# A change to a kernel

A Trainium2 kernel in raw Bass. Each change is traced through the code before it is run; then its result is given, and at the end why.

## The inputs

From the reference program:

~~~python
D_MODEL = 1024
BATCH = 1
SEQ = 512
DEPTH = 2
GRID_W = 64
CTX_LEN = 256
N_MOD = 6
LN_EPS = 1e-6
DEEPNORM_ALPHA = (2 * DEPTH) ** 0.25
DEEPNORM_BETA = (8 * DEPTH) ** -0.25
MLA_HEADS = 8
MLA_Q_RANK = 384
MLA_KV_RANK = 256
MLA_NOPE = 64
MLA_ROPE = 32
MLA_V = 64
MLA_SCALE = (MLA_NOPE + MLA_ROPE) ** -0.5
ROPE_BASE = 10000.0
ATTN_BLOCK = 128
GLA_HEADS = 4
GLA_DK = 64
GLA_DV = 128
GLA_GATE_RANK = 16
GLA_TAU = 16.0
GLA_CHUNK = 64
EV_WIDTHS = (MLA_Q_RANK, MLA_KV_RANK, MLA_ROPE,
             GLA_HEADS * GLA_DK, GLA_HEADS * GLA_DK, GLA_HEADS * GLA_DV, GLA_HEADS * GLA_DV,
             GLA_GATE_RANK, GLA_GATE_RANK)
EV_SPLITS = tuple(sum(EV_WIDTHS[:i + 1]) for i in range(len(EV_WIDTHS) - 1))
EV_IN = sum(EV_WIDTHS)
MIX_OUT = MLA_HEADS * MLA_V + GLA_HEADS * GLA_DV
RG_WIDTH = 1280
RG_BLOCKS = 10
RG_BW = RG_WIDTH // RG_BLOCKS
RG_CONV = 4
RG_CONV_LEFT = 2
RG_C = 8.0
PEER_HEADS = 8
PEER_NK = 128
PEER_N = PEER_NK * PEER_NK
PEER_TOPK = 16
~~~

The reference program's inputs, by name, type and shape:

~~~text
x: float32 [1, 512, 1024]
c: float32 [1, 1024]
ctx: float32 [1, 256, 1024]
c_ctx: float32 [1024]
mod_w: float32 [2, 1024, 6144]
mod_b: float32 [2, 6144]
ln_g: float32 [2, 2, 1024]
ln_b: float32 [2, 2, 1024]
ev_w_in: float32 [1, 1024, 2240]
ev_q_norm: float32 [1, 384]
ev_kv_norm: float32 [1, 256]
ev_w_uq: float32 [1, 384, 768]
ev_w_ukv: float32 [1, 256, 1024]
ev_gla_wa2: float32 [1, 2, 16, 256]
ev_gla_ba: float32 [1, 2, 256]
ev_gla_norm: float32 [1, 512]
ev_w_out: float32 [1, 1024, 1024]
od_w_in: float32 [1, 1024, 2560]
od_conv_w: float32 [1, 4, 1280]
od_conv_b: float32 [1, 1280]
od_gate_w: float32 [1, 2, 2, 10, 128, 128]
od_gate_b: float32 [1, 2, 2, 1280]
od_lambda: float32 [1, 2, 1280]
od_w_out: float32 [1, 1280, 1024]
peer_wq: float32 [2, 1024, 2048]
peer_k1: float32 [2, 128, 128]
peer_k2: float32 [2, 128, 128]
peer_u: float32 [2, 16384, 1024]
peer_v: float32 [2, 16384, 1024]
~~~

## The kernel

This version passes the check below. Parts that the changes do not touch are left out, as marked.

~~~python
from contextlib import ExitStack, contextmanager
from itertools import count
import itertools
import numpy as np
import concourse.bass as bass
from concourse import mybir
F32 = mybir.dt.float32
F16 = mybir.dt.float16
I32 = mybir.dt.int32
U32 = mybir.dt.uint32
ALU = mybir.AluOpType
ACT = mybir.ActivationFunctionType
AX = mybir.AxisListType
P = 128
D = 1024
KD = D // P
SEQ, CTX = 512, 256
TOK = CTX + SEQ
TILES = TOK // P
# ... lines 20 to 25 left out
HEADS, Q_RANK, KV_RANK, NOPE, ROPE, V_DIM = 8, 384, 256, 64, 32, 64
# ... lines 27 to 38 left out
def signals(nc, *names):
# ... lines 40 to 43 left out
    sems = [nc.alloc_semaphore(f"{n}_{stage}") for n in names]
# ... lines 45 to 65 left out
def modulation_vectors(nc, io, mods, ones, cond, H, ident):
    with ExitStack() as c:
        sb = lambda n, s: c.enter_context(nc.sbuf_tensor(n, s, F32))
# ... lines 69 to 71 left out
        with signals(nc, "cond_in", "bias_in", "silu_done", "prod", "added", "stored", "rows_in",
                     *[f"w_in{j}" for j in range(FIRST)]) as sems:
            cond_in, bias_in, silu_done, prod, added, stored, rows_in = sems[:7]
# ... lines 75 to 113 left out
def modulate_columns(nc, mods, H, hh, hl, ident, layer, shift, first_tile, tag):
    o_sh, o_sc = (layer * N_MOD + shift) * D, (layer * N_MOD + shift + 1) * D
    tiles = list(range(first_tile, TILES))
    with ExitStack() as c:
# ... lines 118 to 120 left out
        with signals(nc, "vec_in", "scaled", "modulated", "turned", "high_done", "low_done") as (
                vec_in, scaled, modulated, turned, high_done, low_done):
            with nc.Block() as block:
# ... lines 124 to 157 left out
                def _(act):
                    for i, t in enumerate(tiles):
                        act.wait_ge(turned, i + 1)
                        nc.scalar.activation(hh[:, :, i * P:i * P + P], pt[i % 2][:, :, :], ACT.Copy).then_inc(high_done, 1)
def three_products(high, low, by_high, by_low):
    return (high, by_high), (high, by_low), (low, by_high)
class TableSplit:
# ... lines 165 to 173 left out
    def store(self, sp, i):
# ... lines 175 to 185 left out
    def high(self, act, i):
# ... lines 187 to 190 left out
        self.nc.scalar.activation(self.cut[b][:, 0, :], self.raw[r], ACT.Copy).then_inc(self.high_made, 1)
# ... lines 192 to 210 left out
def project_l0(nc, io, hh, hl, PT, V, parts):
    with ExitStack() as c:
        sb = lambda n, s, d=F32: c.enter_context(nc.sbuf_tensor(n, s, d))
# ... lines 214 to 220 left out
        ps = [c.enter_context(nc.psum_tensor(f"pps{j}", [P, 1024], F32)) for j in range(2)]
        pv = [c.enter_context(nc.psum_tensor(f"ppv{j}", [P, 512], F32)) for j in range(2)]
        with signals(nc, "wv_in", "wv_high", "wv_cut", "v_prod", "v_copied", "w_in0", "w_in1", "w_cut", "prod", "copied",
# ... lines 224 to 228 left out
            with nc.Block() as block:
# ... lines 230 to 245 left out
                def _(pool):
# ... lines 247 to 251 left out
                    with pool.Fori(1, N_PROJ // 2) as it:
                        step.base, step.n = it * 2 - 1, 0
                        for j in range(2):
                            pool.wait_ge(w_in[j], it * 16 + 16)
                            pool.wait_ge(prod, it * 2 + (j + 1))
# ... lines 257 to 259 left out
                def _(pe):
                    pe.sem_inc(prod, 2)
                    with pe.Fori(0, N_PROJ // 2) as it:
                        for j in range(2):
# ... lines 264 to 270 left out
                            last.then_inc(prod, 1)
# ... lines 272 to 281 left out
                def _(act):
                    act.sem_inc(copied, 2)
                    for j in range(2):
                        act.wait_ge(w_in[j], 16)
                        nc.scalar.activation(wh[j][:, :, :], w[j][:, :, :], ACT.Copy).then_inc(w_high, 1)
                    act.dma_start(wv[:, :, :], io["ev_w_v"]).then_inc(wv_in, 16)
                    for x, group in enumerate(groups):
                        if 1 <= x <= N_PROJ:
                            act.wait_ge(prod, x + 2)
                            nc.scalar.activation(PT[:, x - 1, :], ps[(x - 1) % 2][:, 0:TOK], ACT.Copy).then_inc(copied, 1)
# ... lines 292 to 311 left out
def latent_norms(nc, io, PT, ones, ident):
    with ExitStack() as c:
        sb = lambda n, s: c.enter_context(nc.sbuf_tensor(n, s, F32))
# ... lines 315 to 324 left out
        with signals(nc, "ln_in", "squared", "summed", "rooted", "placed", "spread", "own", "eps_set") as (
                ln_in, squared, summed, rooted, placed, spread, own, eps_set):
            with nc.Block() as block:
# ... lines 328 to 332 left out
                def _(pe):
                    for j, (k0, k1) in enumerate(groups):
                        pe.wait_ge(squared, j + 1)
# ... lines 336 to 346 left out
                def _(act):
                    act.wait_ge(eps_set, 1)
                    for j, rank in enumerate((Q_RANK, KV_RANK)):
                        act.wait_ge(summed, j + 1)
                        nc.scalar.activation(roots[:, j * TILES:j * TILES + TILES], sums[j][:, :], ACT.Sqrt, scale=1.0 / rank,
                                             bias=eps[:, :]).then_inc(rooted, 1)
                @block.vector
                def _(dve):
                    step = InOrder(dve, own)
                    nc.vector.memset(eps[:, :], EPS).then_inc(eps_set, 1)
                    for k0, k1 in groups:
                        nc.vector.tensor_tensor(sq[:, k0:k1, :], PT[:, k0:k1, :], PT[:, k0:k1, :], ALU.mult).then_inc(squared, 1)
# ... lines 359 to 375 left out
def attention(nc, io, PT, MIX, ident, halves, HS, parts):
    PAIRS = HEADS // 2
    STEPS = HEADS * TILES
    W_Q, W_K = 3 * P, 2 * NOPE
    with ExitStack() as c:
        sb = lambda n, s: c.enter_context(nc.sbuf_tensor(n, s, F32))
# ... lines 382 to 394 left out
        ps = lambda n, s: c.enter_context(nc.psum_tensor(n, s, F32))
        A = [ps(f"at_A{j}", [P, 1024]) for j in range(2)]
        T = ps("at_T", [P, 1024])
# ... lines 398 to 404 left out
        with signals(nc, *names) as (cs_in, wv_in, w_in0, w_in1, q_done, k_done, v_done, q_copied, k_copied, v_copied, roped, score, maxed,
# ... lines 406 to 414 left out
            with nc.Block() as block:
# ... lines 416 to 433 left out
                def _(pe):
# ... lines 435 to 461 left out
                    def scores(n):
                        h, i = place(n)
                        if n >= 2:
                            pe.wait_ge(exped, n - 1)
# ... lines 466 to 469 left out
                    def turn(n):
# ... lines 471 to 475 left out
                        last.then_inc(turned, 1)
# ... lines 477 to 509 left out
                def _(act):
                    for g in range(PAIRS):
                        for s in range(2):
                            h = 2 * g + s
                            act.wait_ge(q_done, h + 1)
                            nc.scalar.activation(q[0:64, h, :], A[s][0:64, 0:TOK], ACT.Copy).then_inc(q_copied, 1)
                        act.wait_ge(k_done, g + 1)
                        for s in range(2):
                            nc.scalar.activation(k[2 * g + s][0:64, :], T[64 * s:64 * s + 64, 0:TOK], ACT.Copy).then_inc(k_copied, 1)
                        for t in range(2 * g, min(2 * g + 2, TILES)):
                            act.wait_ge(v_done, t + 1)
                            nc.scalar.activation(v[:, :, t, :], C[t % 2][:, :].rearrange("p (h d) -> p h d", d=V_DIM), ACT.Copy).then_inc(v_copied, 1)
                    act.wait_ge(roped, HEADS)
                    for n in range(STEPS + 1):
                        if n < STEPS:
                            act.wait_ge(maxed, n + 1)
                            if n >= 2:
                                act.wait_ge(turned, n - 1)
                            nc.scalar.activation(prob[n % 2][:, 0:keys(n)], A[n % 2][:, 0:keys(n)], ACT.Exp, scale=MLA_SCALE,
                                                 bias=small[:, n % 2, 1:2], accum_out=small[:, n % 2, 2:3]).then_inc(exped, 1)
                        if n >= 1:
                            o = n - 1
                            act.wait_ge(turned, o + 1)
                            if o >= 4:
                                act.wait_ge(av_done, o // 2 - 1)
                            nc.scalar.activation(probT[o % 4][:, 0:keys(o)], T[:, 0:keys(o)], ACT.Copy).then_inc(pt_copied, 1)
# ... lines 536 to 538 left out
                def _(dve):
# ... lines 540 to 549 left out
                    for n in range(STEPS + 3):
                        if 1 <= n <= STEPS:
                            e = n - 1
                            dve.wait_ge(exped, e + 1)
# ... lines 554 to 574 left out
def gla_decays(nc, io, mods, cond, HS, halves, PT, p, g):
    LIM = 80.0 * TAU
    with ExitStack() as c:
        sb = lambda n, s: c.enter_context(nc.sbuf_tensor(f"{n}{p}", s, F32))
# ... lines 579 to 598 left out
        with signals(nc, "loaded", "reset_set", "z_prod", "z_read", "logs", "mid_diff", "cum_done", "total_diff", "exp_done",
# ... lines 600 to 603 left out
            with nc.Block() as block:
# ... lines 605 to 641 left out
                def _(act):
                    step = InOrder(act, aown)
                    for d in range(2):
                        act.wait_ge(z_prod, d + 1)
                        nc.scalar.activation(z[:, d, :], Z[d][:, 0:TOK], ACT.Identity, bias=ba[:, p, d:d + 1]).then_inc(z_read, 1)
# ... lines 647 to 649 left out
                    nc.scalar.activation(az[:, :, :], az[:, :, :], ACT.Ln, bias=1.0).then_inc(logs, 1)
                    act.wait_ge(mid_diff, 1)
                    nc.scalar.activation(ex[:, :, :], z[:, :, :], ACT.Exp, scale=1.0 / TAU).then_inc(exp_done, 1)
                    act.wait_ge(ex_used, 2)
                    nc.scalar.activation(ex[:, :, :], z[:, :, :], ACT.Exp, scale=-1.0 / TAU).then_inc(exp_done, 1)
                    act.wait_ge(ex_used, 3)
                    nc.scalar.activation(ex[:, :, :], cum[:, :, :], ACT.Exp, scale=1.0 / TAU).then_inc(exp_done, 1)
                    act.wait_ge(ex_used, 5)
                    act.wait_ge(total_diff, 1)
                    nc.scalar.activation(ex[:, :, :], az[:, :, :], ACT.Exp, scale=1.0 / TAU).then_inc(exp_done, 1)
# ... lines 660 to 700 left out
def gla_states(nc, V, ident, p, g):
    with ExitStack() as c:
        kwr = c.enter_context(nc.sbuf_tensor(f"g_kwr{p}", [P, 2, TILES, P], F32))
        T = c.enter_context(nc.psum_tensor(f"g_T{p}", [P, 2, 4, P], F32))
        U = [c.enter_context(nc.psum_tensor(f"g_U{j}{p}", [P, 4, GDV], F32)) for j in range(4)]
        slot = lambda ch: U[2 * (ch % 2) + (ch // 2) // 4][:, (ch // 2) % 4, :]
        kw, S, dec = g["kw"], g["S"], g["dec"]
        with signals(nc, "turned", "copied", "update_done", "state_done", "own") as (turned, copied, update_done, state_done, own):
            with nc.Block() as block:
                @block.tensor
                def _(pe):
                    for d in range(2):
# ... lines 713 to 716 left out
                        last.then_inc(turned, 1)
# ... lines 718 to 729 left out
                def _(act):
                    for d in range(2):
                        act.wait_ge(turned, d + 1)
                        nc.scalar.activation(kwr[:, d, 0:4, :], T[:, 0, :, :], ACT.Copy).then_inc(copied, 1)
                        nc.scalar.activation(kwr[:, d, 4:6, :], T[:, 1, 0:2, :], ACT.Copy).then_inc(copied, 1)
# ... lines 735 to 746 left out
def gla_outputs(nc, io, V, MIX, keep, p, g, parts):
    with ExitStack() as c:
        SC = [[c.enter_context(nc.psum_tensor(f"g_SC{b}{d}{p}", [P, P], F32)) for d in range(2)] for b in range(2)]
        O = [c.enter_context(nc.psum_tensor(f"g_O{b}{p}", [P, P], F32)) for b in range(2)]
        qe, ke, qs, S, sc = g["qe"], g["ke"], g["qs"], g["S"], g["sc"]
        count = len(SPLIT_OUTPUTS)
        with signals(nc, "score", "kept", "out_done", "out_copied") as (score, kept, out_done, out_copied), \
                table_split(nc, io, parts, SPLIT_FIRST[2 + p], f"go{p}") as rows:
            with nc.Block() as block:
# ... lines 756 to 799 left out
                def _(act):
                    for n in range(2 * TILES):
                        h, t = divmod(n, TILES)
                        act.wait_ge(out_done, n + 1)
                        nc.scalar.activation(MIX[:, 4 + 2 * p + h, t * P:t * P + P], O[n % 2][:, :], ACT.Copy).then_inc(out_copied, 1)
                        if n in SPLIT_OUTPUTS:
                            rows.high(act, SPLIT_OUTPUTS.index(n))
def gla_norm_gate(nc, io, mods, PT, MIX, ones, ident, early):
    with ExitStack() as c:
        sb = lambda n, s: c.enter_context(nc.sbuf_tensor(n, s, F32))
# ... lines 810 to 815 left out
        with signals(nc, "loaded", "eps_set", "squared", "summed", "rooted", "gated", "weighed", "placed", "spread", "own") as (
                loaded, eps_set, squared, summed, rooted, gated, weighed, placed, spread, own):
            with nc.Block() as block:
# ... lines 819 to 825 left out
                def _(pe):
                    for h in range(GH):
                        pe.wait_ge(squared, h + 1)
# ... lines 829 to 837 left out
                def _(act):
                    for h in range(GH):
                        nc.scalar.activation(sq[:, h, :], MIX[:, 4 + h, :], ACT.Square).then_inc(squared, 1)
# ... lines 841 to 843 left out
                    nc.scalar.activation(roots[:, :], sums, ACT.Sqrt, scale=1.0 / GDV, bias=eps[:, :]).then_inc(rooted, 1)
# ... lines 845 to 865 left out
        sb = lambda n, s, d=F32: c.enter_context(nc.sbuf_tensor(n, s, d))
# ... lines 867 to 872 left out
             "S": sb("g_S", [P, 2, CHUNKS, GDV]),
# ... lines 874 to 905 left out
def project_and_norm(nc, io, mods, H, src, w_name, tiles, layer, which, tag, after=None, out=None, later=None, early={}, parts=None):
# ... lines 907 to 912 left out
    with ExitStack() as c:
        sb = lambda n, s: c.enter_context(nc.sbuf_tensor(f"{tag}_{n}", s, F32))
# ... lines 915 to 924 left out
        ps = [c.enter_context(nc.psum_tensor(f"{tag}_ps{j}", [P, D], F32)) for j in range(2)]
# ... lines 926 to 934 left out
        with signals(nc, "mvec_in", "shifting", "modulated", "turned", "high_done", "low_done", "vec_in", "prod", "read", "var_done", "rooted", "eps_set", "normed", "own", "stored",
# ... lines 936 to 941 left out
            with nc.Block() as block:
# ... lines 943 to 972 left out
                def _(pe):
                    def product(i):
                        if i >= 2:
                            pe.wait_ge(read, i - 1)
# ... lines 977 to 982 left out
                        last.then_inc(prod, 1)
                    def turn(i):
# ... lines 985 to 989 left out
                        last.then_inc(turned, 1)
# ... lines 991 to 1010 left out
                def _(act):
                    def high(i):
                        act.wait_ge(turned, i + 1)
                        nc.scalar.activation(hh[:, :, i * P:i * P + P], pt[i % 2][:, :, :], ACT.Copy).then_inc(high_done, 1)
                    act.wait_ge(eps_set, 1)
                    for i in range(n + 3):
                        if i < n:
                            act.wait_ge(var_done, i + 1)
                            nc.scalar.activation(mv[:, i % YB, 2:3], mv[:, i % YB, 1:2], ACT.Sqrt, bias=eps[:, :]).then_inc(rooted, 1)
# ... lines 1020 to 1024 left out
                def _(dve):
# ... lines 1026 to 1028 left out
                    def gather(i):
# ... lines 1030 to 1032 left out
                        if w_name:
                            dve.wait_ge(prod, i + 1)
# ... lines 1035 to 1037 left out
                        nc.vector.tensor_tensor(yi[:, :], f, vec[1 if t < CTX_TILES else 0][:, :], ALU.mult).then_inc(read, 1)
                        dve.wait_ge(read, i + 1)
# ... lines 1040 to 1044 left out
                    def scale(i):
# ... lines 1046 to 1051 left out
                    def modulate(i):
# ... lines 1053 to 1057 left out
                        if i >= 2:
                            dve.wait_ge(turned, i - 1)
# ... lines 1060 to 1072 left out
                    for i in range(n + 3):
                        if i < n:
                            gather(i)
                        if 1 <= i <= n:
                            scale(i - 1)
# ... lines 1078 to 1100 left out
def table_ring(nc, layer):
    with ExitStack() as c:
        ring = lambda n, d: [c.enter_context(nc.sbuf_tensor(f"ca_{n}{b}{layer}", [P, KD, P], d)) for b in range(RING)]
        ur, uh, ul = ring("ur", F32), ring("uh", F16), ring("ul", F16)
# ... lines 1105 to 1109 left out
def split_ring(nc, layer):
    with ExitStack() as c:
        us = [c.enter_context(nc.sbuf_tensor(f"ca_us{b}{layer}", [P, 2, KD, P], F16)) for b in range(SPLIT_RING)]
        yield SplitRing(us, c.enter_context(signals(nc, *[f"u_in{b}" for b in range(SPLIT_RING)])))
def peer_scores(nc, io, hh, hl, scores, layer, first_tile, ring, parts):
# ... lines 1115 to 1118 left out
    with ExitStack() as c:
        w = [c.enter_context(nc.sbuf_tensor(f"sc_w{j}{layer}", [P, KD, P], F32)) for j in range(2)]
        wh = [c.enter_context(nc.sbuf_tensor(f"sc_wh{j}{layer}", [P, KD, P], F16)) for j in range(2)]
        wl = [c.enter_context(nc.sbuf_tensor(f"sc_wl{j}{layer}", [P, KD, P], F16)) for j in range(2)]
# ... lines 1123 to 1127 left out
        S = [c.enter_context(nc.psum_tensor(f"sc_S{j}{layer}", [P, 8, P], F32)) for j in range(2)]
        with signals(nc, "keys_in", "w_in0", "w_in1", "q_prod", "q_copied", "s_prod", "s_copied", "stored0", "stored1",
                     "w_cut", "pown", "w_high") as (keys_in, w_in0, w_in1, q_prod, q_copied, s_prod, s_copied, stored0, stored1, w_cut, pown, w_high):
# ... lines 1131 to 1135 left out
            with nc.Block() as block:
# ... lines 1137 to 1158 left out
                def _(pool):
                    step = InOrder(pool, pown)
# ... lines 1161 to 1192 left out
                def _(act):
# ... lines 1194 to 1196 left out
                    for j in range(2):
                        act.wait_ge(w_in[j], 16)
                        nc.scalar.activation(wh[j][:, :, :], w[j][:, :, :], ACT.Copy).then_inc(w_high, 1)
                    for it in range(N // 2):
                        for j in range(2):
                            act.wait_ge(q_prod, it * 2 + (j + 3))
                            act.wait_ge(s_prod, it * 2 + (j + 1))
                            nc.scalar.activation(qT[j][:, 0:nt * P], Q[j][:, 0:nt * P], ACT.Copy).then_inc(q_copied, 1)
# ... lines 1205 to 1244 left out
def choose_and_activate(nc, io, ident, hh, hl, scores, gates, acts, chosen_rows, chosen_gates, layer, first_tile, kept, u_rows, dots, ring, parts):
# ... lines 1246 to 1251 left out
    B = 8
    STEPS = P // B
    TURNS = 2
    E = STEPS // TURNS
    ahead, beside, midway_at = {4: (11, 15, 9), 3: (17, 19, 12)}[nt]
    ready = parts is not None
    u_in = ring.u_in
    if not ready:
# ... lines 1260 to 1267 left out
    first_dots, by_step, BY_CHOICE = {1: ((24,), [1, 2] * (STEPS // 2), 16), 2: ((20, 26), [3, 3, 2, 3, 2, 3, 2, 3] * (STEPS // 8), 14)}[NG]
    FIRST_DOTS = sum(first_dots)
    upto_step = list(itertools.accumulate(by_step, initial=0))
    BY_STEPS = upto_step[STEPS]
    UG = 4
    BY_TILE = BY_STEPS + BY_CHOICE
    assert tail >= 0 and CT % 2 == 0 and pre % RING == 0 and (ready or CT % RING == 0)
    assert FIRST_DOTS + nt * BY_TILE - BY_CHOICE == SLOTS
    def chunk_of_dot(x):
# ... lines 1277 to 1279 left out
        if r < BY_STEPS:
            step = max(e for e in range(STEPS) if upto_step[e] <= r)
            return pre + ahead + n * CT + beside * (step + 1) // STEPS
        return pre + (n + 1) * CT + ahead * (r - BY_STEPS) // BY_CHOICE
    low_at = lambda x: max(0, (2 * STEPS * x - 2 * STEPS + beside) // (2 * beside))
    with ExitStack() as c:
        sb = lambda n, s, d=F32: c.enter_context(nc.sbuf_tensor(f"ca_{n}{layer}", s, d))
# ... lines 1287 to 1291 left out
        ids = sb("ids", [P, 2, PH, PTOP], F16)
# ... lines 1293 to 1295 left out
        row_f = sb("row_f", [P, PH * PTOP])
        col_f = sb("col_f", [P, 4, PH * PTOP])
        places2 = sb("places2", [P, 2, 2, PH * 8, 2], F16)
        picked = sb("picked", [P, 2 * PH * 8 * PTOP], F16)
        ex = sb("ex", [P, 2, PH, 8])
        sm = sb("sm", [P, PH, 2])
        tick = sb("tick", [1, 1])
        sel = sb("sel", [P, 3, PH * PTOP])
        iota = sb("iota", [P, P], F16)
        cols = sb("cols", [P, 4, P], F16)
        iota32 = sb("iota32", [P, P])
        iota2 = sb("iota2", [P, P, 2], F16)
# ... lines 1308 to 1313 stand in the diff
        hp = c.enter_context(nc.psum_tensor(f"ca_hp{layer}", [P, D], F32))
        G = [c.enter_context(nc.psum_tensor(f"ca_G{j}{layer}", [P, B, P], F32)) for j in range(2)]
# ... lines 1316 to 1325 stand in the diff
                def gates_of(n):
                    done = 0
                    for e in range(STEPS):
                        while done * STEPS < beside * (e + 1):
                            chunk(n, pre + ahead + done)
                            done += 1
                        step_of(n, e)
                def choices_of(n, last):
                    for x in range(ahead):
                        if last is not None:
                            for part in range(PARTS * x // ahead, PARTS * (x + 1) // ahead):
                                store(last, part)
                        chunk(n, pre + x)
                        if x == midway_at:
                            midway(n + NG)
                    choose(n)
                for x in range(pre):
                    chunk(0, x)
                    for g in range(NG):
                        if x == ((5, 15)[g] if NG > 1 else 3 * pre // 4):
                            begin(g)
                        if x == ((7, 18)[g] if NG > 1 else 3 * pre // 4 - 1):
                            midway(g)
                def between(n):
                    begin(n + NG)
                    gates_of(n)
                    choices_of(n + 1, n)
                choices_of(0, None)
                if unrolled:
                    for n in range(nt - 1):
                        between(n)
                else:
                    with eng.Fori(0, nt - 1) as n:
                        between(n)
                gates_of(nt - 1)
                for x in range(PARTS):
                    store(nt - 1, x)
                for x in range(tail):
                    chunk(nt, pre + x)
            with nc.Block() as block:
                @block.sync
                def _(sp):
                    if ready:
# ... lines 1369 to 1382 left out
                def _(pool):
                    def low(k, j):
                        if ready:
# ... lines 1386 to 1395 left out
                    def gather(x):
                        if x == UG - 1:
                            pool.wait_ge(rows_ready, 1)
                        elif x < UG:
                            pool.wait_ge(chosen, 1)
                        else:
                            pool.wait_ge(dotted, x - UG + 1)
                        if x % (PH * PTOP) == 0:
                            pool.wait_ge(chosen, x // (PH * PTOP) + 1)
                        pool.sem_inc(issuing, 1)
                        nc.gpsimd.indirect_dma_start(ug[x % UG][:, :], None, u_rows,
                                                     bass.IndirectOffsetOnAxis(ap=chosen_rows[:, x:x + 1], axis=0)).then_inc(ug_in[x % UG], 16)
                    issued = 0
                    for x in range(0 if ready else PCH):
                        if x >= RING:
                            low(x // RING, x % RING)
                        while issued < SLOTS and (pre if issued < UG else chunk_of_dot(issued - UG)) + 2 <= x:
# ... lines 1413 to 1418 left out
                def _(pe):
                    def chunk(n, x):
                        b, j = x % 2, x % RING
                        if ready:
# ... lines 1423 to 1433 left out
                            for x, (lhs, rhs) in enumerate(three_products(high, low, hh, hl)):
                                for a, w in spans:
                                    last = nc.tensor.matmul(A[b][:, a:a + w], lhs[:, k, :], rhs[:, k, a:a + w],
                                                            start=(k == 0 and x == 0), stop=(k == KD - 1 and x == 2))
                        last.then_inc(first_done, 1)
                    def choose(n):
                        pe.wait_ge(chosen, n + (1 + NG))
                        pe.wait_ge(read, n * STEPS + 2)
                        for x in range(3):
                            last = nc.tensor.transpose(T[:, x, :], sel[:, x, :], ident[:, :])
                        last.then_inc(turned, 1)
# ... lines 1445 to 1450 stand in the diff
                            for part in (1, 2):
                                last = nc.tensor.matmul(G[j][:, x, :], one(part), one(0), start=(part == 1), stop=(part == 2))
                        last.then_inc(prod, 1)
                    pe.sem_inc(first_done, RING)
                    nothing = lambda *_: None
                    schedule(pe, chunk, nothing, nothing, choose, gate_step, nothing, unrolled=True)
                @block.scalar
                def _(act):
                    def cast(n, x):
                        j = x % RING
                        act.wait_ge(u_in[j], n * (CT // RING * 16) + (x // RING * 16 + 16))
                        nc.scalar.activation(uh[j][:, :, :], ur[j][:, :, :], ACT.Copy).then_inc(u_split, 1)
                        if low_by[j] == "dma":
                            nc.scalar.activation(ul[j][:, :, :], ur[j][:, :, :], ACT.Copy, scale=-1.0).then_inc(u_split, 1)
                    def chunk(n, x):
                        b = x % 2
                        if not ready and not (isinstance(n, int) and (n * CT + x + RING - 1 >= PCH or n * CT + x == 0)):
                            cast(n, x + RING - 1)
                        act.wait_ge(first_done, n * CT + (x + 1 + RING))
                        act.wait_ge(act_stored[b], n * (CT // 2 * 16) + (x // 2 * 16 + 16))
                        nc.scalar.activation(ga[b][:, :], A[b][:, 0:NT], ACT.Gelu).then_inc(gelu_done, 1)
                        act.wait_ge(gelu_done, n * CT + (x + 3))
                        act.dma_start(acts[bass.ds(n * CT + x, 1), :, 0:NT].rearrange("o p t -> p (o t)"), ga[b][:, :]).then_inc(act_stored[b], 16)
                    def load_scores(n):
                        act.wait_ge(s_read, n + 1)
                        tile = TILES - 2 - n if isinstance(n, int) and n + 1 < NG else n + (first_tile + 1 - NG)
                        act.dma_start(s[:, :, :], scores[bass.ds(tile, 1)].rearrange("o p (h k) -> p (o h) k", h=2 * PH)).then_inc(score_in, 16)
# ... lines 1478 to 1489 stand in the diff
                        act.dma_start(gates[bass.ds(n + first_tile, 1), :, rows, :].rearrange("o b a t -> b (o a t)"), stage[:, rows, :].rearrange("p a t -> p (a t)")).then_inc(gate_stored, 16)
                    act.sem_inc(gelu_done, 2)
                    act.sem_inc(read, 2)
                    for b in range(2):
                        act.sem_inc(act_stored[b], 16)
                    act.sem_inc(gate_stored, 16)
# ... lines 1496 to 1502 stand in the diff
                @block.vector
                def _(dve):
                    step = InOrder(dve, own)
                    gstep = InOrder(dve, gown)
                    def settle():
                        step.wait()
                        step.mark(nc.vector.memset(tick[:, :], 0.0))
                    def low(n, x):
                        j = x % RING
                        if not ready and low_by[j] == "vector" and not (isinstance(n, int) and n * CT + x < RING):
                            dve.wait_ge(u_split, n * (CT // RING * split_upto[-1]) + (x // RING * split_upto[-1] + split_upto[j]))
# ... lines 1514 to 1534 left out
                    def dot_product(x):
                        if x > 0 and x % (PH * PTOP) == 0:
                            dve.wait_ge(dotted, x)
                            nc.vector.tensor_copy(hp[:, :], kept[x // (PH * PTOP)][:, :]).then_inc(rows_ready, 1)
                            dve.wait_ge(rows_ready, x // (PH * PTOP) + 1)
                        dve.wait_ge(ug_in[x % UG], x // UG * 16 + 16)
                        nc.vector.scalar_tensor_tensor(ug[x % UG][:, :], ug[x % UG][:, :], 1.0, hp[:, :], ALU.mult, ALU.mult,
                                                       accum_out=dots[:, x:x + 1]).then_inc(dotted, 1)
                    def pick_numbers(between):
                        where = pos[:, :, :, :].rearrange("p q h k -> p (q h k)")
                        pair = lambda x: x.rearrange("p (q n) -> p q n", q=2).unsqueeze(3).broadcast_to([P, 2, PH * 8, 2])
                        row, col = places2[:, :, 0, :, :], places2[:, :, 1, :, :]
# ... lines 1547 to 1551 left out
                        step.mark(nc.vector.tensor_copy(row, pair(row_f[:, :])))
# ... lines 1553 to 1558 left out
                        step(nc.vector.scalar_tensor_tensor(col, pair(col_f[:, 3, :]), -float(RECT_AT[3]), pair(col_f[:, 0, :]), ALU.add, ALU.max))
                        for q, among in enumerate((8, 16)):
# ... lines 1561 to 1563 left out
                            step(nc.vector.tensor_tensor(mask.rearrange("p n (a b) -> p n a b", b=2),
                                                         places2[:, q, :, :, :].rearrange("p s n b -> p (s n) b").unsqueeze(2).broadcast_to(shape),
                                                         iota[:, 0:among].rearrange("p (a b) -> p a b", b=2).unsqueeze(1).broadcast_to(shape), ALU.is_equal))
# ... lines 1567 to 1577 left out
                    def choices(n, tile, first_chunk, chunks, gathered=None, first_dot=0, dots_here=0):
# ... lines 1579 to 1598 left out
                        if n == 0:
                            dve.wait_ge(iota_in, 16)
                            gstep(nc.vector.tensor_copy(iota[:, :], iota32[:, :]))
                            gstep(nc.vector.tensor_copy(iota2[:, :, :], iota32[:, :].unsqueeze(2).broadcast_to([P, P, 2])))
# ... lines 1603 to 1617 left out
                        nc.vector.tensor_tensor(ex[:, :, :, :], best[:, :, :, :], best[:, 0, :, 0:1].unsqueeze(1).broadcast_to([P, 2, PH, 8]),
                                                ALU.subtract).then_inc(shifted, 1)
                        dve.wait_ge(shifted, n + 1)
# ... lines 1621 to 1624 left out
                        dve.wait_ge(exped, n + 1)
# ... lines 1626 to 1630 left out
                        dve.sem_inc(chosen, 1)
# ... lines 1632 to 1634 left out
                    dve.sem_inc(hot_done, 2)
                    dve.sem_inc(prod, 2)
                    def turn(n, k):
                        gstep.base, gstep.n = n * (STEPS * 2) + k * (E * 2) + 2, 0
                        for e in range(E):
                            j = e % 2
                            first = k * (E * B) + e * B
                            dve.wait_ge(prod, n * STEPS + k * E + (e + 1))
                            if e == 0:
                                dve.wait_ge(cols_done, n * 2 + 2)
                            shape = [P, B // 2, P, 2]
# ... lines 1646 to 1652 stand in the diff
                            for x in range(beside):
                                if low_at(x) == k * E + e:
                                    low(n, pre + ahead + x)
                            for x in range(upto_step[k * E + e], upto_step[k * E + e + 1]):
                                dot_product(FIRST_DOTS + n * BY_TILE + x)
                    def gates_of(n):
                        dve.wait_ge(turned, n + 1)
                        nc.vector.tensor_copy(cols[:, 0:3, :], T).then_inc(cols_done, 1)
                        dve.wait_ge(cols_done, n * 2 + 1)
                        nc.vector.tensor_tensor(cols[:, 3, :], T[:, 2, :], cols[:, 2, :], ALU.subtract).then_inc(cols_done, 1)
                        for k in range(TURNS):
                            turn(n, k)
                    choices(0, 0, 0, pre // NG, 0)
                    dve.wait_ge(rows_ready, 1)
# ... lines 1667 to 1677 left out
def combine_with_dots(nc, io, gates, acts, chosen_rows, chosen_gates, dots, ACC, layer, first_tile, mods, early, halves):
# ... lines 1679 to 1695 left out
    with ExitStack() as c:
        sb = lambda n, s, d=F32: c.enter_context(nc.sbuf_tensor(f"ex_{n}{layer}", s, d))
# ... lines 1698 to 1702 left out
        vh = [in_spare(1, 0, D), sb("vh", [P, GC, D], F16)]
        vl = [sb(f"vl{b}", [P, GC, D], F16) for b in range(2)]
        wh = [in_spare(0, b, NT) for b in range(2)]
        wl = [in_spare(0, 2, NT), sb("wl", [P, GC, NT], F16)]
# ... lines 1707 to 1714 left out
        with signals(nc, *names) as sems:
# ... lines 1716 to 1720 left out
            with nc.Block() as block:
# ... lines 1722 to 1777 left out
                def _(act):
                    def value(q, k, x):
                        act.wait_ge(v_in[q * GC + x], k * 16 + 16)
                        nc.scalar.activation(vh[q][:, x, :], vr[q][x][:, :], ACT.Copy).then_inc(v_high, 1)
                    def weight(g, q, x):
                        act.wait_ge(weighed, g * GC + (x + 1 + GC))
                        nc.scalar.activation(wh[q][:, x, :], ar[x][:, :], ACT.Copy).then_inc(w_high, 1)
# ... lines 1785 to 1802 left out
                    for b in range(GT):
                        nc.scalar.activation(ACC[:, TILES - 1 - b, :], sum_ps[b][:, :], ACT.Copy).then_inc(sum_copied, 1)
# ... lines 1805 to 1884 left out
def rglru(nc, io, hh, hl, MIX, rates, early):
    ZC, ZX = RG_LEFT, RG_LEFT + CTX + (RG_CONV - 1 - RG_LEFT) + RG_LEFT
    ZN = ZX + SEQ + (RG_CONV - 1 - RG_LEFT)
    with ExitStack() as c:
        sb = lambda n, s: c.enter_context(nc.sbuf_tensor(f"rg_{n}", s, F32))
        lam, dx, ds, du, dp = (sb(n, [P, RG_N, 2]) for n in ("lam", "dx", "ds", "du", "dp"))
        wp = [sb(f"wp{j}", [P, 2, KD, P]) for j in range(2)]
        ph, pl = ([c.enter_context(nc.sbuf_tensor(f"rg_{n}{j}", [P, 2, KD, P], F16)) for j in range(2)] for n in ("ph", "pl"))
# ... lines 1893 to 1899 left out
        ps = lambda n, s: c.enter_context(nc.psum_tensor(f"rg_{n}", s, F32))
        B = ps("B", [P, 512])
        Z = ps("Z", [P, 1024])
        G = [ps(f"G{g}", [P, 1024]) for g in range(2)]
        with signals(nc, "wp_in0", "wp_in1", "wg_in0", "wg_in1", "proj", "copied", "conv", "gate", "sig", "decayed",
# ... lines 1905 to 1919 left out
            with nc.Block() as block:
# ... lines 1921 to 1955 left out
                def _(pe):
# ... lines 1957 to 1967 left out
                    def branch(m, j):
                        pe.wait_ge(wp_cut, m * 4 + (2 * j + 6))
                        pe.wait_ge(copied, m * 4 + (2 * j + 2))
                        project(B[:, :], 0, j, CTX, SEQ).then_inc(branch_done, 1)
# ... lines 1972 to 1986 left out
                def _(act):
                    step = InOrder(act, aown)
                    def cast(m, j):
# ... lines 1990 to 1994 left out
                        for b in (1, 0):
                            if isinstance(m, int) and m * 2 + j + b == 0:
                                act.wait_ge(wp_in[0], 16)
                            nc.scalar.activation(ph[j][:, b], wp[j][:, b], ACT.Copy).then_inc(wp_high, 1)
                    def near(m, j):
                        act.wait_ge(proj, m * 4 + (2 * j + 2))
                        step.mark(nc.scalar.activation(z[j][:, ZC:ZC + CTX], Z[:, 0:CTX], ACT.Copy))
                        nc.scalar.activation(z[j][:, ZX:ZX + SEQ], Z[:, CTX:TOK], ACT.Copy).then_inc(copied, 1)
                    def branch(m, j):
                        act.wait_ge(branch_done, m * 2 + (j + 3))
                        act.wait_ge(y_done, m * 2 + (j + 1))
                        nc.scalar.activation(gb[j][:, :], B[:, :], ACT.Gelu).then_inc(copied, 1)
                    def far(m, j, following):
                        act.wait_ge(y_done, m * 2 + (j + 1))
                        for d in range(2):
                            act.wait_ge(gate, m * 4 + (2 * j + d + 1))
                            nc.scalar.activation(r[d][:, :], G[0][:, 0:TOK], ACT.Sigmoid, bias=cn[j][:, 9 + 2 * d:10 + 2 * d]).then_inc(sig, 1)
                            nc.scalar.activation(i[j][d][:, :], G[1][:, 0:TOK], ACT.Sigmoid, bias=cn[j][:, 10 + 2 * d:11 + 2 * d]).then_inc(sig, 1)
# ... lines 2013 to 2017 left out
                        for d in range(2):
                            nc.scalar.activation(a[j][d][:, :], r[d][:, :], ACT.Exp, scale=cn[j][:, 2 * d:2 * d + 1]).then_inc(decayed, 1)
                            nc.scalar.activation(a2[j][d][:, :], r[d][:, :], ACT.Exp, scale=cn[j][:, 13 + d:14 + d])
                            nc.scalar.activation(t[j][d][:, :], r[d][:, :], ACT.Tanh, scale=cn[j][:, 2 * d + 1:2 * d + 2]).then_inc(decayed, 1)
                        for d in range(2):
                            act.wait_ge(squared, m * 4 + (2 * j + d + 1))
# ... lines 2024 to 2030 left out
                    nc.scalar.activation(dx[:, :, :], dx[:, :, :], ACT.Exp, scale=-1.0).then_inc(exped, 1)
# ... lines 2032 to 2034 left out
                def _(dve):
# ... lines 2036 to 2059 left out
                    def far(m, j, following):
# ... lines 2061 to 2067 left out
                        for d in range(2):
                            dve.wait_ge(decayed, m * 8 + (4 * j + 2 * d + 2))
                            nc.vector.scalar_tensor_tensor(t[j][d][:, :], a2[j][d][:, :], 1.0, t[j][d][:, :], ALU.add, ALU.mult).then_inc(squared, 1)
                            dve.wait_ge(squared, m * 4 + (2 * j + d + 1))
# ... lines 2072 to 2088 left out
                    def decay_rates():
                        step = InOrder(dve, rated)
                        v = lambda t: t[:, :, :]
                        dve.wait_ge(exped, 1)
# ... lines 2093 to 2116 left out
def peer(nc, io, mods, dram, H, kept, hh, hl, ident, layer, first_tile, after=None, out=None, later=None, parts=None):
# ... lines 2118 to 2133 left out
def build(nc, io, out):
    with ExitStack() as c:
        sb = lambda n, s: c.enter_context(nc.sbuf_tensor(n, s, F32))
# ... lines 2137 to 2146 left out
        parts = nc.dram_tensor("u_parts", [PCH, P, 2, D], F16, kind="Internal").ap()
# ... lines 2148 to 2180 left out
def more_inputs(give, a, k_major, swap):
    n_freq = ROPE // 4
    inv = np.power(np.float32(10000.0), -np.arange(n_freq, dtype=np.float32) / np.float32(n_freq)).astype(np.float32)
    row = np.repeat(np.arange(SEQ // 64, dtype=np.float32), 64)
    col = np.tile(np.arange(64, dtype=np.float32), SEQ // 64)
# ... lines 2186 to 2256 left out
~~~

## The check

Each version is built for the chip and then run in the instruction-level simulator with its race detector on. The run must end, and the outputs must be finite and agree with the reference within bounds. A version can fail by a data race, a semaphore race, a deadlock, NaN or inf, wrong values, a read of memory that it has not written, or a refusal by the build. The simulator fills memory that was never written with NaN and refuses most reads of bytes that still belong to an earlier tile.

## Change 1, to the kernel above

~~~diff
--- before.py
+++ after.py
@@ -1308,6 +1308,8 @@
         unused = [x[:, a:a + B // 2, (TOK - 2 * P):TOK].rearrange("p a (n b) -> p a n b", b=2) for x in (hh, hl) for a in (0, B // 2)]
         equal = unused[0:2]
         hot = [[sb(f"hot{j}{part}", [P, B // 2, P, 2], F16) for part in range(2)] + [unused[2 + j]] for j in range(2)]
+        if ready:
+            minus_first = iota32
         stage = sb("stage", [P, P, P])
         ug = [sb(f"ug{x}", [P, D]) for x in range(UG - 1)] + [HS]
         A = [c.enter_context(nc.psum_tensor(f"ca_A{b}{layer}", [P, 512], F32)) for b in range(2)]
@@ -1316,10 +1318,10 @@
         T = G[0][:, 0:3, :]
         names = ("act_stored0", "act_stored1", "issuing", "first_done", "gelu_done", "iota_in", "score_in", "s_read",
                  "shifted", "exped", "chosen", "turned", "cols_done", "hot_done", "prod", "read", "gate_stored",
-                 "own", "gown", "pown", "rows_ready", "dotted") + tuple(f"ug_in{x}" for x in range(UG))
+                 "own", "gown", "pown", "rows_ready", "dotted", "minus_made", "squared", "first_hot") + tuple(f"ug_in{x}" for x in range(UG))
         with signals(nc, *names) as (
                 act_stored0, act_stored1, issuing, first_done, gelu_done, iota_in, score_in, s_read,
-                shifted, exped, chosen, turned, cols_done, hot_done, prod, read, gate_stored, own, gown, pown, rows_ready, dotted, *ug_in):
+                shifted, exped, chosen, turned, cols_done, hot_done, prod, read, gate_stored, own, gown, pown, rows_ready, dotted, minus_made, squared, first_hot, *ug_in):
             act_stored = (act_stored0, act_stored1)
             u_src = io["peer_u"][layer]
             def schedule(eng, chunk, begin, midway, choose, step_of, store, unrolled=False):
@@ -1445,6 +1447,8 @@
                     def gate_step(n, e):
                         j = e % 2
                         pe.wait_ge(hot_done, n * STEPS + (e + 3))
+                        if ready:
+                            pe.wait_ge(first_hot, n * STEPS + (e + 1))
                         pe.wait_ge(read, n * STEPS + (e + 1))
                         for x in range(B):
                             one = lambda part: hot[j][part][:, x // 2, :, x % 2]
@@ -1478,12 +1482,31 @@
                     def exponentials(n):
                         act.wait_ge(shifted, n + 1)
                         nc.scalar.activation(ex[:, :, :, :], ex[:, :, :, :], ACT.Exp).then_inc(exped, 1)
+                    def make_first_hot(n, e):
+                        j = e % 2
+                        act.wait_ge(prod, n * STEPS + (e + 1))
+                        for x in range(B):
+                            nc.scalar.activation(hot[j][0][:, x // 2, :, x % 2], iota[:, :], ACT.Square,
+                                                 bias=minus_first[:, e * B + x:e * B + x + 1]).then_inc(squared, 1)
+                        act.wait_ge(squared, n * (STEPS * B) + (e * B + B))
+                        nc.scalar.activation(hot[j][0][:, :, :, :], hot[j][0][:, :, :, :], ACT.Relu, scale=-1.0, bias=1.0).then_inc(first_hot, 1)
+                    def begin_gates(n):
+                        if not ready:
+                            return
+                        act.wait_ge(gown, 2)
+                        act.wait_ge(cols_done, n * 2 + 1)
+                        nc.scalar.activation(minus_first[:, :], cols[:, 0, :], ACT.Copy, scale=-1.0).then_inc(minus_made, 1)
+                        act.wait_ge(minus_made, n + 1)
+                        for e in range(2):
+                            make_first_hot(n, e)
                     def gate_step(n, e):
                         if e == 0:
                             act.wait_ge(gate_stored, n * (16 * PARTS) + 16)
                         act.wait_ge(prod, n * STEPS + (e + 3))
                         nc.scalar.activation(stage[:, :, e * B:e * B + B], G[e % 2][:, :, :].rearrange("p x i -> p i x"),
                                              ACT.Copy).then_inc(read, 1)
+                        if ready and e + 2 < STEPS:
+                            make_first_hot(n, e + 2)
                     def store(n, part):
                         act.wait_ge(read, n * STEPS + (STEPS + 2))
                         rows = slice(part * (P // PARTS), (part + 1) * (P // PARTS))
@@ -1496,7 +1519,7 @@
                     act.dma_start(s[:, :, :], scores[TILES - 1].rearrange("p (h k) -> p h k", h=2 * PH)).then_inc(score_in, 16)
                     act.dma_start(iota32[:, :], io["iota"]).then_inc(iota_in, 16)
                     nc.scalar.activation(hp[:, :], HS[:, :], ACT.Copy).then_inc(rows_ready, 1)
-                    schedule(act, chunk, load_scores, exponentials, lambda n: None, gate_step, store)
+                    schedule(act, chunk, load_scores, exponentials, begin_gates, gate_step, store)
                     for b in range(2):
                         act.wait_ge(act_stored[b], 8 * PCH + 16)
                     act.wait_ge(gate_stored, 16 * PARTS * nt + 16)
@@ -1646,7 +1669,8 @@
                             row = iota2[:, :, :].unsqueeze(1).broadcast_to(shape)
                             col = lambda x: cols[:, x, bass.ds(first, B)].rearrange("p (a b) -> p a b", b=2).unsqueeze(2).broadcast_to(shape)
                             gstep.mark(nc.vector.tensor_tensor(equal[j], row, col(1), ALU.is_equal))
-                            nc.vector.tensor_tensor(hot[j][0][:, :, :, :], row, col(0), ALU.is_equal)
+                            if not ready:
+                                nc.vector.tensor_tensor(hot[j][0][:, :, :, :], row, col(0), ALU.is_equal)
                             gstep.wait()
                             gstep(nc.vector.tensor_tensor(hot[j][2], equal[j], col(3), ALU.mult))
                             nc.vector.tensor_tensor(hot[j][1][:, :, :, :], equal[j], col(2), ALU.mult).then_inc(hot_done, 1)
~~~

### Trace

1. The diff, in order.
   - `minus_first = iota32` when `ready`: an alias, with no new bytes.
   - Three semaphores, `minus_made`, `squared`, `first_hot`, are added to the names and to the unpacking.
   - PE `gate_step` gains a wait on `first_hot` when `ready`.
   - ACT gains `make_first_hot` and `begin_gates`. They read `iota`, `cols[:, 0]`, `minus_first` and, for the in-place Relu, `hot[j][0]`, and write `minus_first` and `hot[j][0]`. `gate_step` calls `make_first_hot(n, e + 2)`.
   - ACT's `choose` slot becomes `begin_gates`.
   - DVE no longer writes `hot[j][0]` when `ready`.

2. Names. The tuple gains "minus_made", "squared", "first_hot" after "dotted" and before the `ug_in` names. The unpacking gains the same three at the same place before `*ug_in`, so no semaphore shifts. When `ready` is false, `minus_first` is unbound, but `begin_gates` returns first and the other call of `make_first_hot` is guarded.

3. Does overwriting `iota32` destroy data still needed? The printed readers are DVE's two copies under `if n == 0`: `gstep(...iota...)` and `gstep(...iota2...)`. ACT issues `act.wait_ge(gown, 2)` before writing. `turn` sets `gstep.base = n * (STEPS * 2) + k * (E * 2) + 2`, so exactly two marks precede the turns, and those are these two copies. The value 2 therefore means both reads have completed. The DMA that filled `iota32` precedes them through `iota_in`. All printed `gown` increments come from DVE. The same wait covers ACT's first read of `iota`, which the first copy wrote.

4. Does ACT read `cols[:, 0, :]` after its write? `cols_done` rises twice per tile: the copy of `T` makes it 2n+1 and the subtraction makes it 2n+2. ACT waits for 2n+1: 1 at n=0, 3 at n=1, 7 at n=3. The subtraction writes `cols[:, 3]`, disjoint from ACT's read.
   Could the next tile's copy overtake ACT's read? DVE waits `turned >= n+2`. PE's `choose(n+1)` first waits `read >= (n+1)*16 + 2`. With the seed of 2, that needs all sixteen `read` increments of tile n, and those follow ACT's `minus_made` wait. The read is ordered.

5. `minus_first` is written, then waited on by `minus_made >= n+1`, one increment per tile. The next tile's write follows Squares that were each awaited through `squared`. The RAW and WAR on one engine are both closed by semaphores.

6. `squared` counts: B=8 per call and 16 calls per tile make 128 = STEPS*B. At n=0: e=0 waits 8, e=1 waits 16, e=15 waits 128. At n=1, e=0 waits 136. Each wait equals the running total, so the in-place Relu starts after all eight Squares.

7. `first_hot` counts: calls run for e=0 and 1 in `begin_gates` and for 2..15 from `gate_step` e=0..13, which makes 16. PE waits n*16+e+1: 1 at first, 8 at e=7, 16 at e=15, 17 at n=1. The increment is on the Relu itself, which the Trainium skill's PSUM page gives as firing at completion of the engine instruction.

8. Can ACT overwrite `hot[j][0]` while PE still reads it? `act.wait_ge(prod, n * STEPS + (e + 1))`, with `prod` seeded to 2 by DVE. After PE step e-2 of tile n, `prod` is 2+16n+(e-1) = 16n+e+1, exactly the wait. For n=0, e=0 and 1 the seed suffices, and nothing has used the buffer. For n=1, e=0 the wait is 17, reached after step 14 of tile 0, the last user of j=0. The matmuls of a step complete in program order and the last one increments, so the reads are finished.

9. Are the values equal to the removed `is_equal`? DVE's `first = k*E*B + e*B` selects columns `first + 2a + b`, placed at `hot[:, a, :, b]`. ACT puts x at `x // 2, :, x % 2` with bias column `e*B + x`, e running over 0..15; these agree. The Square is (i - c)^2, at most 16129, below the fp16 limit. A value rounded in fp16 stays at least 1 whenever i differs from c. Relu(1 - v) then gives exactly 1 at v=0 and 0 otherwise. Eight Squares times 128 cover all of [4, 128, 2], so the Relu meets no unwritten bytes.

10. Operands. `iota` is fp16 in SBUF, the bias is an fp32 [128,1] column, and the output is fp16 in SBUF at a step of two elements; the PSUM word rule does not apply. The Trainium skill's ScalarE page gives `func(scale * in + bias)` with scale and bias as immediates or per-partition pointers. `bias=1.0` already appears on the Ln, and Copy with `scale=-1.0` on the low cast.

11. Does the earlier blocking of ACT close a cycle? `begin_gates(n)` runs after the `ahead` chunks, after `exponentials(n + NG)`, and before `load_scores(n + NG)`. It needs DVE's copy of `T`, hence PE's `choose(n)`, hence `chosen >= n+1+NG`. That choice needs the exponentials just issued and scores loaded by an earlier `begin`. PE's preceding chunks need Gelus that ACT has already issued. The score load now delayed serves a later choice, not this tile's gates.
    DVE's own list around lines 1667 to 1677 is left out; the printed `chosen` count fits that order.

12. Inside the steps: PE step 0 needs `first_hot` 1, made before any `gate_step`. ACT `gate_step(0)` waits `prod` 3, then makes e=2, needing `prod` 3 again. PE step 1 meanwhile needs `first_hot` 2, already present. Step e+2 needs only step e's evacuation. At e=13, the call makes 15; at 14 and 15 nothing is made. No cycle.

13. Removed DVE write: `hot_done` still hangs on `hot[j][1]`, and PE now waits on both producers. The neighbour `gstep.mark(...equal...)` followed by `gstep.wait()` keeps its own ordering of `equal[j]`. PE's overwrite of `T` in `G[0]` still follows `hot_done`, which follows both DVE reads of `T`.

14. Weighing: the riskiest new access is the reuse of `iota32` as `minus_first`, closed by `act.wait_ge(gown, 2)`; next is the write to `hot[j][0]`, closed by the `prod` wait. Counts, coverage and values agree for first, middle and last trips. The forecast is a pass, with remaining doubt in the left-out DVE schedule.

Verdict before the run: it passes the check (chance of passing: 88 in 100).

### Result

The version passed the check.

## Why change 1 passed

A near version failed with a data race:

~~~text
PsumBankConflict: PSUM bank conflict (core 0): Activation READ(ca_G00) and the earlier DVE READ(ca_G00) both use PSUM bank 4, partitions 0-31, and nothing orders them: the earlier instruction is DVE instruction #1195 and engine Activation is only synchronized with DVE instructions through #1191.
Prior Instruction I-13740 : DVE TensorTensor wait:S[cols_done_23]>=1 out=[dt.float16@ca_cols0_set+384:[[512, 128], [1, 128]]] in=[dt.float32@ca_G00_set+256:[[1024, 128], [1, 128]], dt.float16@ca_cols0_set+256:[[512, 128], [1, 128]]] op=AluOpType.subtract  update:S[cols_done_23]++1
[cut]
~~~

From that version to this one (the hunks that bear on the fault; 2 others are left out):

~~~diff
--- before.py
+++ after.py
@@ -1487,18 +1486,15 @@
                         j = e % 2
                         act.wait_ge(prod, n * STEPS + (e + 1))
-                        for h in range(2):
-                            for x in range(B // 2):
-                                token = e * B + h * (B // 2) + x
-                                nc.scalar.activation(squares[:, x // 2, :, x % 2], iota[:, :], ACT.Square,
-                                                     bias=minus_first[:, token:token + 1]).then_inc(squared, 1)
-                            act.wait_ge(squared, n * (STEPS * B) + (e * B + (h + 1) * (B // 2)))
-                            nc.scalar.activation(hot[j][0][:, h * (B // 4):(h + 1) * (B // 4), :, :], squares[:, :, :, :], ACT.Relu,
-                                                 scale=-1.0, bias=1.0).then_inc(first_hot, 1)
+                        for x in range(B):
+                            nc.scalar.activation(hot[j][0][:, x // 2, :, x % 2], iota[:, :], ACT.Square,
+                                                 bias=minus_first[:, e * B + x:e * B + x + 1]).then_inc(squared, 1)
+                        act.wait_ge(squared, n * (STEPS * B) + (e * B + B))
+                        nc.scalar.activation(hot[j][0][:, :, :, :], hot[j][0][:, :, :, :], ACT.Relu, scale=-1.0, bias=1.0).then_inc(first_hot, 1)
                     def begin_gates(n):
                         if not ready:
                             return
                         act.wait_ge(gown, 2)
-                        act.wait_ge(turned, n + 1)
-                        nc.scalar.activation(minus_first[:, :], T[:, 0, :], ACT.Copy, scale=-1.0).then_inc(minus_made, 1)
+                        act.wait_ge(cols_done, n * 2 + 1)
+                        nc.scalar.activation(minus_first[:, :], cols[:, 0, :], ACT.Copy, scale=-1.0).then_inc(minus_made, 1)
                         act.wait_ge(minus_made, n + 1)
                         for e in range(2):
~~~

The easiest place to break was ACT's fetch of the first-choice indices at the start of each tile. They first appear in `T`, which is `G[0][:, 0:3, :]` in PSUM, and DVE reads that bank twice: the copy into `cols[:, 0:3, :]`, then the subtract from `T[:, 2, :]`.

For `T` the near version waited only `act.wait_ge(turned, n + 1)`, PE's signal, and copied from `T[:, 0, :]`. The message names the DVE subtract (#1195, `wait:S[cols_done_23]>=1`) and an Activation read of `ca_G00`, bank 4, partitions 0-31, with Activation synchronized only through DVE #1191. The Activation instruction itself is cut; it is the `minus_first` copy, because ACT's only other printed reads of `G[0]`, those into `stage`, follow `prod` and so `hot_done` and both DVE reads.

Here `act.wait_ge(cols_done, n * 2 + 1)` is followed by a read of `cols[:, 0, :]` in SBUF. DVE's concurrent subtract still reads `T`, but writes `cols[:, 3, :]`, disjoint from ACT's read. Waiting for 2n+1 alone would not order a PSUM read after the subtract; the changed source removes the conflict.

The deciding rule is in the message and in the Trainium skill's PSUM page: two engines on one bank and quadrant at the same time collide, two reads included, even at different columns.

The trace in hindsight. The forecast was right. Step 4 decided it: `cols_done` reaches 2n+1 after the copy, and the subtraction writes a disjoint column. It did not state that fetching from SBUF keeps ACT off `T`'s bank, the hazard the near run shows, and step 14 ranked the `iota32` reuse first.

Step 12 is false at "Step e+2 needs only step e's evacuation": PE's step e+2 also waits `hot_done` at 16n+e+5 and `first_hot` at 16n+e+3, besides `read` at 16n+e+3. No cycle follows from these waits.

Step 3 rested on the left-out `InOrder`, step 9 on left-out index values, and step 11 on the left-out DVE tail. The pass settles those doubts for the simulator only; a chip run is not run.

To carry over. When a change gives a second engine a read of a PSUM tile that another engine is also reading, check every read of that bank and quadrant, not only the producer's signal; a read of a copy already in SBUF needs the wait for that copy, and the next overwrite of the copy must be held until that read is done.
